# A change to a kernel

A Trainium2 kernel in raw Bass. Each change is traced through the code before it is run; then its result is given, and at the end why.

## The inputs

From the reference program:

~~~python
D_MODEL = 1024
BATCH = 1
SEQ = 256
DEPTH = 2
CHUNK = 64
Q_BLOCK = 128
ROPE_BASE = 10000.0
EPS = 1e-6
MLA_HEADS = 8
MLA_NOPE = 64
MLA_ROPE = 32
MLA_V = 64
MLA_Q_LORA = 256
MLA_KV_LORA = 128
FOX_HEADS = 8
FOX_DIM = 64
RET_HEADS = 4
RET_QK = 256
RET_V = 512
N_GROUPS = 4
EXPERTS_PER_GROUP = 8
N_EXPERTS = N_GROUPS * EXPERTS_PER_GROUP
TOP_K = 2
D_EXPERT = 512
MOE_BLOCK = 128
N_EVEN = (DEPTH + 1) // 2
N_ODD = DEPTH // 2
EVEN_IN = MLA_Q_LORA + MLA_KV_LORA + MLA_ROPE + 3 * FOX_HEADS * FOX_DIM + FOX_HEADS
EVEN_MIX = MLA_HEADS * MLA_V + FOX_HEADS * FOX_DIM
ODD_IN = 2 * RET_HEADS * RET_QK + 2 * RET_HEADS * RET_V
ODD_MIX = RET_HEADS * RET_V
kernel_name = 'hybrid_mla_fox_retention_hmoe'
_drawn_inputs = setup_inputs
def setup_inputs(seed: int = 0) -> dict:
    key = jax.random.key(seed)
    ks = jax.random.split(key, 24)
    nrm = lambda k, shape, fan_in: jax.random.normal(k, shape, jnp.float32) * (fan_in ** -0.5)
    gain = lambda k, shape: 1.0 + 0.02 * jax.random.normal(k, shape, jnp.float32)
    return {
        'x': jax.random.normal(ks[0], (BATCH, SEQ, D_MODEL), jnp.float32),
        'ln_mix_e': gain(ks[1], (N_EVEN, D_MODEL)),
        'w_in_e': nrm(ks[2], (N_EVEN, D_MODEL, EVEN_IN), D_MODEL),
        'ln_q_e': gain(ks[3], (N_EVEN, MLA_Q_LORA)),
        'w_uq_e': nrm(ks[4], (N_EVEN, MLA_Q_LORA, MLA_HEADS * (MLA_NOPE + MLA_ROPE)), MLA_Q_LORA),
        'ln_kv_e': gain(ks[5], (N_EVEN, MLA_KV_LORA)),
        'w_ukv_e': nrm(ks[6], (N_EVEN, MLA_KV_LORA, MLA_HEADS * (MLA_NOPE + MLA_V)), MLA_KV_LORA),
        'b_f_e': 3.0 + 0.5 * jax.random.normal(ks[7], (N_EVEN, FOX_HEADS), jnp.float32),
        'w_out_e': nrm(ks[8], (N_EVEN, EVEN_MIX, D_MODEL), EVEN_MIX),
        'ln_mix_o': gain(ks[9], (N_ODD, D_MODEL)),
        'w_in_o': nrm(ks[10], (N_ODD, D_MODEL, ODD_IN), D_MODEL),
        'w_out_o': nrm(ks[11], (N_ODD, ODD_MIX, D_MODEL), ODD_MIX),
        'ln_ffn': gain(ks[12], (DEPTH, D_MODEL)),
        'w_rg': nrm(ks[13], (DEPTH, D_MODEL, N_GROUPS), D_MODEL),
        'b_rg': 0.01 * jax.random.normal(ks[14], (DEPTH, N_GROUPS), jnp.float32),
        'w_re': nrm(ks[15], (DEPTH, D_MODEL, N_EXPERTS), D_MODEL),
        'b_re': 0.01 * jax.random.normal(ks[16], (DEPTH, N_EXPERTS), jnp.float32),
        'w_gate': nrm(ks[17], (DEPTH, N_EXPERTS, D_MODEL, D_EXPERT), D_MODEL),
        'w_up': nrm(ks[18], (DEPTH, N_EXPERTS, D_MODEL, D_EXPERT), D_MODEL),
        'w_down': nrm(ks[19], (DEPTH, N_EXPERTS, D_EXPERT, D_MODEL), D_EXPERT),
        'ln_f': gain(ks[20], (D_MODEL,)),
    }
def setup_inputs(seed=0):
    import zlib
    import numpy as np
    out = dict(_drawn_inputs(seed))
    spreads = {}
    factors = {'ln_q_e': 3.503, 'ln_f': 8.715, 'b_rg': 3.245, 'b_re': 3.544}
    for name, (base, spread) in spreads.items():
        noise = np.random.default_rng([zlib.crc32(name.encode()), seed]).standard_normal(out[name].shape)
        drawn = base * np.exp(spread * noise) if base else spread * noise
        out[name] = __import__('jax').numpy.asarray(drawn.astype(out[name].dtype))
    for name, factor in factors.items():
        out[name] = (out[name] * factor).astype(out[name].dtype)
    return out
~~~

## The kernel

This version passes the check below. Parts that the changes do not touch are left out, as marked.

~~~python
import concourse.bass as bass
from concourse import mybir
from contextlib import ExitStack
import numpy as np
F32 = mybir.dt.float32
F32R = mybir.dt.float32r
I32 = mybir.dt.int32
ACT = mybir.ActivationFunctionType
ALU = mybir.AluOpType
AX = mybir.AxisListType
P = 128
SEQ = 256
TC = SEQ // P
D = 1024
DC = D // P
# ... lines 16 to 18 left out
QK = NOPE + ROPE
# ... lines 20 to 23 left out
RH, RQK, RV = 4, 256, 512
GROUPS, PER, EXPERTS, DE = 4, 8, 32, 512
NR = GROUPS + EXPERTS
SLOTS = 32
ROUNDS = SEQ // SLOTS
RING = 11
UNIT = 4096
EVEN_UNITS, ODD_UNITS = 7, 16
BODY_UNITS = 3 * PER
# ... lines 33 to 47 left out
    def done(self, name):
        assert self.names[self.next] == name, (name, self.names[self.next])
        self.next += 1
        return 1
    def at(self, name):
        return self.names.index(name) + 1
# ... lines 54 to 87 left out
def build(nc, x_in, ln_mix_e, w_in_e, ln_q_e, w_uq_e, ln_kv_e, w_ukv_e, b_f_e, w_out_e,
# ... lines 89 to 91 left out
    with ctx:
        def sb(name, shape, dt=F32):
            return ctx.enter_context(nc.sbuf_tensor(name, shape, dt))
        def sem(name):
            return ctx.enter_context(nc.semaphore(name))
        base = (nc.sbuf_base + 31) // 32 * 32
        AT_A = RING * UNIT
        NA = 4696
        AT_XN = AT_A + NA
        AT_CONST = AT_XN + TC * D
        AT_SMALL = AT_CONST + 384
# ... lines 103 to 105 left out
        def at(floats, name, shape, dt=F32):
            return nc.alloc_sbuf_tensor_at(name, shape, dt, offset=base + 4 * floats)[tuple(slice(None) for _ in shape)]
        ring = at(0, "ring", [P, RING, UNIT])
        xn = at(AT_XN, "xn", [P, TC, D])
        const = at(AT_CONST, "const", [P, NFIXED])
        small = at(AT_SMALL, "small", [P, 1008])
        def C(name, rows=P):
# ... lines 113 to 148 left out
        gain_o = at(9 * UNIT + 2048, "gain_odd", [P, D])
        vr = at(9 * UNIT + 3072, "vr", [P, TC, RV])
        sg = at(10 * UNIT, "sg", [P, TC, RV])
        yr = at(10 * UNIT + 1024, "yr", [P, TC, RV])
        yh = at(10 * UNIT + 2048, "y_high", [P, TC, 4, P], F32R)
        yl = at(10 * UNIT + 3072, "y_low", [P, TC, 4, P], F32R)
        xg = at(AT_A, "xg", [P, DC, 4 * SLOTS])
        sel = at(AT_A + 1024, "sel", [P, TC, PER, SLOTS])
        gsel = at(AT_A + 1536, "gsel", [P, TC, PER, SLOTS])
        act_g = at(AT_A + 2048, "act_g", [P, P])
        hid = at(AT_A + 2176, "hid", [P, P])
        hidT = at(AT_A + 2304, "hidT", [P, 4, SLOTS])
        ye = at(AT_A + 2432, "ye", [P, D])
        gT = at(AT_A + 3456, "gT", [P, SEQ])
        asg = at(AT_A + 3712, "asg", [P, TC, GROUPS, PER])
        gates = at(AT_A + 3776, "gates", [P, TC, EXPERTS])
        place = at(AT_A + 3840, "place", [P, TC, EXPERTS])
# ... lines 166 to 171 stand in the diff
        ones = cut(1)
        all_ones = ones.broadcast_to([P, P])
# ... lines 174 to 179 left out
        std = cut(2)
        rstd = cut(2)
# ... lines 182 to 215 left out
        total = ctx.enter_context(nc.psum_tensor("total", [P, TC, D], F32))
        acc = [total[:, i // 2, (i % 2) * 512:(i % 2 + 1) * 512] for i in range(4)]
        wk = [ctx.enter_context(nc.psum_tensor(f"wk{i}", [P, 512], F32)) for i in range(4)]
# ... lines 219 to 222 left out
        gain_in = [sem(f"gain{b}_loaded") for b in range(2)]
# ... lines 224 to 228 left out
        moe_here = [[sem(f"moe{l}_slot{s}_loaded") for s in range(RING)] for l in range(2)]
# ... lines 230 to 235 left out
        act_s = sem("act_steps")
        dve_s = sem("dve_steps")
# ... lines 238 to 241 left out
        rounds_set = [sem(f"rounds{l}_set") for l in range(2)]
        stored = sem("out_stored")
# ... lines 244 to 250 stand in the diff
        odd_drained = [sem(f"odd_bank{b}_drained") for b in range(4)]
        O = {n: sem(f"o_{n}") for n in ("qT_done", "kT_done", "v_done", "sT_done", "sg_done", "y_done", "yT_done",
                                        "sq_done", "std_done",
                                        "ms_done", "rs_done", "ra_done", "yh_done", "out0", "out1")}
        def norm_steps(e):
            chunks = range(TC)
            transposed = [f"{e}:xT{i}" for i in range(4)]
            if e in ("ffn0", "ffn1"):
                return {"pe": transposed, "dve": [f"{e}:xa0", f"{e}:xn0", f"{e}:xa1", f"{e}:xn1", f"{e}:xT3", f"{e}:rs", f"{e}:lg"],
                        "act": [f"{e}:{s}" for s in ("sb0", "ms0", "sa0", "std0", "sb1", "ms1", "xT0", "xT1", "sa1", "xT2", "std1", "xs0", "xs1")]}
# ... lines 261 to 267 stand in the diff
            drains = [[f"{e}:xT{b}" for b in range(k, 4, 2)] for k in range(2)]
            return {"act": act + drains[0], "dve": dve + drains[1], "pe": transposed}
        N = {e: norm_steps(e) for e in ("mix0", "ffn0", "mix1", "ffn1", "fin")}
# ... lines 271 to 277 left out
        PE = Steps(N["mix0"]["pe"] + ["Z0", "Z1", "QF0", "CQ", "CK", "QF1", "QA0", "QB0", "QA1", "QB1",
# ... lines 279 to 286 left out
        A = Steps(N["mix0"]["act"] + ["exh0", "exh1", "Z0", "Z1", "sq4", "std4", "QF0", "CQ", "kpe", "zabs", "zexp", "zln",
                                      "QF1", "QA0", "QB0", "QA1", "QB1", "KN0", "KN2", "VM0", "QT0", "QT2"]
                  + att_act + N["ffn0"]["act"] + router_act(0) + N["mix1"]["act"] + N["ffn1"]["act"] + router_act(1)
                  + N["fin"]["act"])
# ... lines 291 to 296 left out
        V = Steps(N["mix0"]["dve"] + ["exl0", "exl1", "zlog", "ms4", "cqn", "kpe", "CK", "logf",
                                      "rope0", "rope1", "KN1", "KN3", "VM1", "KF0", "QT1", "QT3"] + att_dve
                  + N["ffn0"]["dve"] + router_dve(0) + N["mix1"]["dve"]
                  + N["ffn1"]["dve"] + router_dve(1) + N["fin"]["dve"])
# ... lines 301 to 320 left out
        MOE_UNITS = GROUPS * BODY_UNITS
# ... lines 322 to 350 left out
        def _(sp):
            x_v = x_in.rearrange("b (c p) d -> p (b c) d", p=P)
            for c in range(TC):
                sp.dma_start(x[:, c, :], x_v[:, c, :]).then_inc(x_in_sem[c], 16)
            sp.dma_start(gain_e[:, :], ln_mix_e[0:1, :].broadcast_to([P, D])).then_inc(first_gain_in, 16)
            sp.dma_start(const[:, :], consts[:, 0:NFIXED]).then_inc(const_in, 16)
            w = w_in_e[0].rearrange("(p c) n -> p c n", c=DC)
            sp.dma_start(z_w[:, :, 0:FQ], w[:, :, 0:FQ]).then_inc(even_here[0], 16)
            sp.dma_start(z_w[:, :, FQ:ZC], w[:, :, FQ + 3 * FW:]).then_inc(even_here[0], 16)
            def load_even(u):
                sp.dma_start(wide(1 + u), w[:, :, FQ + u * FW:FQ + (u + 1) * FW]).then_inc(even_here[1 + u], 16)
            load_even(0)
            sp.dma_start(uq_w, w_uq_e[0].rearrange("(c p) n -> p c n", p=P)).then_inc(even_here[4], 16)
            sp.dma_start(ukv_w, w_ukv_e[0]).then_inc(even_here[4], 16)
            load_even(1)
            load_even(2)
            sp.dma_start(masks[:, :], consts[:, NFIXED:]).then_inc(masks_in, 16)
            wo = w_out_e[0].rearrange("(u c p) n -> u p c n", u=2, c=4)
            sp.wait_ge(pe_s, PE.at("Z1"))
            sp.wait_ge(ready, 5)
            sp.dma_start(tall(EVEN_SLOT[6]), wo[1]).then_inc(even_here[6], 16)
            sp.wait_ge(pe_s, PE.at("QF1"))
            sp.dma_start(tall(EVEN_SLOT[5]), wo[0]).then_inc(even_here[5], 16)
            gate_v = w_gate.rearrange("l e (p c) n -> (l e) p (c n)", c=DC)
            up_v = w_up.rearrange("l e (p c) n -> (l e) p (c n)", c=DC)
# ... lines 376 to 383 stand in the diff
                    sp.wait_ge(moe_used[l], u + 1)
                    load_expert_part(l, u)
                sp.wait_ge(rounds_set[l], 1)
                n = sp.value_load(rounds[0:1, l:l + 1], min_val=1, max_val=ROUNDS)
                with sp.If(n > 1):
                    with sp.Fori(1, n) as r:
                        for u in range(MOE_UNITS):
                            before = u + 1 if u >= RING else unit_used(last_unit(l, moe_slot(l, u)))
                            sp.wait_ge(moe_used[l], r * MOE_UNITS + before)
# ... lines 393 to 395 left out
            for u in (0, 1, 2, 3, 4, 5, 6, 8, 7, 9, 10):
                sp.wait_ge(pe_s, PE.at(left_at[u]))
# ... lines 398 to 401 left out
            def load_odd(j):
# ... lines 403 to 409 left out
                elif kind == "wo":
                    sp.dma_start(tall(s), wo2[h]).then_inc(odd_here[s], 16)
                else:
                    first = 2 * RH * RQK + (RH * RV if kind == "g" else 0)
                    sp.dma_start(wide(s), wi[:, :, h * RV + first:(h + 1) * RV + first]).then_inc(odd_here[s], 16)
            def moe0_left(slot):
                sp.wait_ge(moe_used[0], n0 * MOE_UNITS + unit_used(last_unit(0, slot)))
            moe0_left(9)
            sp.dma_start(gain_o[:, :], ln_mix_o[0:1, :].broadcast_to([P, D])).then_inc(gain_in[0], 16)
            for j in range(4):
                moe0_left(odd_parts(j)[1])
                load_odd(j)
                if j == 0:
                    sp.dma_start(odd[:, :], consts_odd).then_inc(odd_in, 16)
# ... lines 424 to 426 left out
            for j in range(4, ODD_UNITS):
                sp.wait_ge(odd_used, 2 + j - 3)
                load_odd(j)
            for u, used in zip(range(3, RING - 1), (13, 14, 15, 15, 16, 16, 16)):
                sp.wait_ge(odd_used, 2 + used)
                load_expert_part(1, u)
            sp.wait_ge(dve_s, V.at("ffn1:xn1"))
            load_expert_part(1, RING - 1)
            n1 = rest_of_experts(1)
            sp.wait_ge(moe_used[1], n1 * MOE_UNITS + unit_used(last_unit(1, 9)))
            sp.dma_start(gain_o[:, :], ln_f[None, :].broadcast_to([P, D])).then_inc(gain_in[0], 16)
# ... lines 438 to 443 stand in the diff
        def _(pool):
            def bcast(ap, n):
# ... lines 446 to 449 left out
            stage_g = ring[:, 0, DC * ZC:DC * (ZC + 2 * GROUPS)].rearrange("p (l n) -> p l n", l=2)
            stage_e = ring[:, 0, DC * (ZC + 2 * GROUPS):DC * (ZC + 2 * NR)].rearrange("p (l n) -> p l n", l=2)
            pool.dma_start(br[:, 0, 0:GROUPS], bcast(b_rg[0:1, :], GROUPS)).then_inc(small_in, 16)
            pool.dma_start(br[:, 1, 0:GROUPS], bcast(b_rg[1:2, :], GROUPS)).then_inc(small_in, 16)
            pool.dma_start(br[:, 0, GROUPS:], bcast(b_re[0:1, :], EXPERTS)).then_inc(small_in, 16)
            pool.dma_start(br[:, 1, GROUPS:], bcast(b_re[1:2, :], EXPERTS)).then_inc(small_in, 16)
# ... lines 456 to 467 left out
            pool.wait_ge(dve_s, V.at("mix0:xn1"))
            pool.dma_start(gain_e[:, :], bcast(ln_ffn[0:1, :], D)).then_inc(gain_in[1], 16)
# ... lines 470 to 493 left out
            pool.wait_ge(dve_s, V.at("mix1:xn1"))
            pool.dma_start(gain_o[:, :], bcast(ln_ffn[1:2, :], D)).then_inc(gain_in[1], 16)
            gating(1)
        @block.tensor
        def _(pe):
            ident = C("ident")
            def every_eighth(v, k):
                return v.rearrange("p (a b) -> p b a", b=DC)[:, k, :]
            def transposed_norm(e):
                for c in range(TC):
                    pe.wait_ge(dve_s, V.at(f"{e}:xn{c}"))
# ... lines 505 to 513 left out
            def tok(c):
                return slice(c * P, (c + 1) * P)
            def split_project(dst, stat, mov, split=None, pieces=2, n=DC, first=True, last_one=True, passed=None):
                for k in range(n):
# ... lines 518 to 525 left out
                    last = nc.tensor.matmul(dst, sl, mh, start=False, stop=(k == n - 1 and last_one),
                                            skip_group_check=True)
# ... lines 528 to 554 left out
            def feature_major(u, m, bank):
                hi, lo = (shaped(part[s_], UNIT, DC) for s_ in even_parts(u))
                cols = slice(m * P, (m + 1) * P)
# ... lines 558 to 662 left out
            def even_out(u, c, hf, first, n):
                hi, lo = (shaped(part[s_], UNIT, 4) for s_ in even_parts(5 + u))
                cols = slice(hf * 512, (hf + 1) * 512)
# ... lines 666 to 672 left out
            def value_rows(c, quarters):
                hi, lo = (shaped(part[s_], UNIT, DC) for s_ in even_parts(3))
                for k in range(2 * quarters[0], 2 * quarters[-1] + 2):
                    if k % 2 == 0:
                        even_half(3)(k // 2)
                    for n, (st, mv) in enumerate(((exh, hi), (exh, lo), (exl, hi))):
                        last = nc.tensor.matmul(acc[2 if c == 0 else 0][:, :], st[:, k, tok(c)], mv[:, k, :],
                                                start=(k == 0 and n == 0), stop=(k == DC - 1 and n == 2),
                                                skip_group_check=True)
# ... lines 682 to 758 left out
            for k in range(1, 3):
                for c in range(TC):
                    for hf in range(2):
                        even_out(1, c, hf, k, 1)
# ... lines 763 to 765 left out
            def experts(l):
                m = M[l]
                e_ = f"ffn{l}"
                transposed_norm(e_)
                pe.wait_ge(ready, 5)
                for c in range(TC):
# ... lines 772 to 780 stand in the diff
                nc.tensor.matmul(wk[2][:, 0:32], all_ones, a_[0], start=True, stop=False)
                nc.tensor.matmul(wk[2][:, 0:32], all_ones, a_[1], start=False, stop=True).then_inc(pe_s, PE.done(f"ct{l}"))
# ... lines 783 to 785 left out
                keep_running(2)
                for n in ("y_ready", "combined"):
# ... lines 788 to 791 left out
                with pe.Fori(0, nr) as r:
                    for i in range(GROUPS):
                        it = r * GROUPS + i
# ... lines 795 to 809 stand in the diff
                            quad = e // 4
                            if e % 4 == 0:
                                pe.wait_ge(m["g_copied"], it * 2 + (quad + 1))
                                for half in range(2):
                                    b = wk[2 - half]
                                    for k in range(4):
                                        for c in range(TC):
                                            last = nc.tensor.matmul(
                                                b[:, k * P:(k + 1) * P], every_eighth(xn[:, c, :], 4 * half + k),
                                                sel[:, c, 4 * quad:4 * quad + 4, :].rearrange("p e s -> p (e s)"),
# ... lines 820 to 822 left out
                            def up_or_gate(part):
                                here(3 * e + part)
                                w_ = wide(moe_slot(l, i * BODY_UNITS + 3 * e + part))
                                for k in range(DC):
                                    if part == 0 and e % 4 == 0 and k % 4 == 0:
                                        pe.wait_ge(m[f"xg_copied{k // 4}"], it * 2 + (quad + 1))
# ... lines 829 to 834 left out
                            if e % 4 == 0:
                                pe.wait_ge(m["gsel_ready"], it + 1)
                                for c in range(TC):
                                    last = nc.tensor.matmul(
# ... lines 839 to 845 stand in the diff
                            pe.sem_inc(moe_used[l], 1)
                            here(3 * e + 2)
# ... lines 848 to 853 stand in the diff
                                                            start=(k == 0), stop=(k == 3))
# ... lines 855 to 861 stand in the diff
            pe.sem_inc(odd_used, 2)
            def fill(name, hp):
# ... lines 864 to 866 left out
            def parts(kind, hp):
                j = ODD_ORDER.index((kind, hp))
                hi, lo = (shaped(part[s_], UNIT, 4 if kind == "wo" else DC) for s_ in odd_parts(j))
# ... lines 870 to 874 left out
            def qk(hp, between=None):
                hi, lo, quarter = parts("qk", hp)
                for j, name in enumerate("qk"):
                    b, f = fill(name, hp)
                    for m_ in range(2):
                        if between and (j, m_) == (1, 1):
                            between(hp - 1)
                        cols = slice(j * RQK + m_ * P, j * RQK + (m_ + 1) * P)
# ... lines 883 to 913 left out
            def turn(hp):
# ... lines 915 to 920 left out
            def out_proj(hp):
                hi, lo, quarter = parts("wo", hp)
                for c in range(TC):
                    pe.wait_ge(O["yT_done"], (2 * hp + c + 1))
                    for hf in range(2):
                        cols = slice(hf * 512, (hf + 1) * 512)
# ... lines 927 to 946 left out
        def _(act):
# ... lines 948 to 953 left out
            def preload(function):
                k = warmed[0]
                warmed[0] += 1
                nc.scalar.activation(warm[:, 1 + k:2 + k], warm[:, 0:1], function)
            def root_mean(e, c, junk):
                src = x[:, c, :] if e == "mix0" else total[:, c, :]
# ... lines 960 to 966 left out
            def norm_stats(e, arrived):
                for c in range(TC):
                    arrived(c)
                    root_mean(e, c, xn[:, c, :])
                    root(e, c)
# ... lines 972 to 983 left out
            def high(u_slot, h_slot, n, first, done, pieces=2, which=None):
                for i in range(pieces) if which is None else (which,):
                    if i == 0:
                        first()
                    cols = slice(i * n // pieces, (i + 1) * n // pieces)
# ... lines 989 to 1001 left out
            norm_stats("mix0", lambda c: act.wait_ge(x_in_sem[c], 16))
# ... lines 1003 to 1045 left out
            for c in range(TC):
                for i, name in enumerate(("QA", "QB")):
                    act.wait_ge(pe_s, PE.at(f"{name}{c}"))
                    nc.scalar.activation(q_tok[:, c, i * 384:(i + 1) * 384], wk[banks[f"{name}{c}"]][:, 0:384], ACT.Copy,
                                         scale=QK ** -0.5).then_inc(act_s, A.done(f"{name}{c}"))
# ... lines 1051 to 1078 left out
            for a in range(16):
                if a == 3:
# ... lines 1081 to 1085 left out
                    nc.scalar.activation(vf[:, 0, :], acc[2], ACT.Copy).then_inc(act_s, A.done("VF0"))
# ... lines 1087 to 1096 left out
            def experts(l, arrived):
# ... lines 1098 to 1100 left out
                def upper_squares(c):
                    arrived(c)
                    if c:
                        act.wait_ge(act_s, A.at(f"{e_}:sa0"))
# ... lines 1105 to 1134 left out
                preload(ACT.Silu)
                act.wait_ge(rounds_set[l], 1)
                nr = act.value_load(rounds[0:1, l:l + 1], min_val=1, max_val=ROUNDS)
                with act.Fori(0, nr) as r:
                    for i in range(GROUPS):
                        it = r * GROUPS + i
                        for e in range(PER):
                            n_ = it * PER + e
                            if e % 4 == 0:
                                act.wait_ge(m["gath_ready"], it * 4 + (e // 2 + 1))
                                nc.scalar.activation(xg[:, 0:4, :],
                                                     wk[2][:, :].rearrange("p (c s) -> p c s", c=4), ACT.Copy
                                                     ).then_inc(m["xg_copied0"], 1)
                            act.wait_ge(m["gu_ready"], n_ + 1)
# ... lines 1149 to 1162 stand in the diff
                h_slot, s_ = odd_parts(j)
                def first():
                    here = sum(32 if ODD_ORDER[n][0] == "qk" else 16 for n in range(j % 4, j + 1, 4))
                    act.wait_ge(odd_here[s_], here)
                    if j < 2:
                        act.wait_ge(moe_used[0], nr0 * MOE_UNITS + unit_used(last_unit(0, h_slot)))
                    else:
                        act.wait_ge(odd_used, j + 1)
                high(s_, h_slot, UNIT, first, odd_high, 4)
            odd_high_of(0)
# ... lines 1173 to 1179 stand in the diff
                root_mean("mix1", c, yr[:, :, :].rearrange("p c n -> p (c n)"))
                act.wait_ge(act_s, A.at(f"mix1:sa{c}"))
            nc.scalar.activation(std, ss, ACT.Sqrt, scale=1.0 / D, bias=eps[:, 0:1]
                                 ).then_inc(act_s, A.done("mix1:std"))
            preload(ACT.Silu)
# ... lines 1185 to 1188 left out
            def values(hp):
                for c in range(TC):
                    b, d = got(f"v{c}", hp)
                    act.wait_ge(dve_s, V.at("mix1:rs"))
                    ins = nc.scalar.activation(vr[:, c, :], b[:, :], ACT.Copy, scale=row_r2[:, c:c + 1])
# ... lines 1194 to 1196 left out
            def gate(hp):
                for c in range(TC):
                    b, d = got(f"g{c}", hp)
                    nc.scalar.activation(sg[:, c, :], b[:, :], ACT.Silu, scale=row_r[:, c:c + 1]).then_inc(d, 1)
                    act.wait_ge(d, (odd_use(f"g{c}", hp)[1] + 2))
                    act.sem_inc(O["sg_done"], 1)
            def stats(hp):
# ... lines 1204 to 1208 left out
                nc.scalar.activation(std, ms, ACT.Sqrt).then_inc(O["std_done"], 1)
# ... lines 1210 to 1220 left out
            for h in range(RH):
# ... lines 1222 to 1224 left out
                if h < RH - 1:
                    odd_high_of(4 * h + 5)
                    odd_high_of(4 * h + 6)
                    values(h + 1)
                    odd_high_of(4 * h + 7)
# ... lines 1230 to 1237 stand in the diff
            def link(ins):
                links[0] += 1
                ins.then_inc(chain_v, 1)
                dve.wait_ge(chain_v, links[0])
            tt, ts, stt = nc.vector.tensor_tensor, nc.vector.tensor_scalar, nc.vector.scalar_tensor_tensor
            def norm(e, arrived, gain, gain_loaded, loads=1):
                for c in range(TC):
                    arrived(c)
                    dve.wait_ge(act_s, A.at(f"{e}:std{c}"))
# ... lines 1247 to 1262 stand in the diff
                    nc.vector.tensor_copy(xnT[:, 4:8, c * P:(c + 1) * P],
                                          wk[2 * c + 1][:, :].rearrange("p (k t) -> p k t", k=4)
                                          ).then_inc(dve_s, V.done(f"{e}:xT{2 * c + 1}"))
            def drain(dst, name, src):
                dve.wait_ge(pe_s, PE.at(name))
                nc.vector.tensor_copy(dst, src).then_inc(dve_s, V.done(name))
            def low(u_slot, h_slot, n, highs, done, pieces=2, which=None):
                for i in range(pieces) if which is None else (which,):
                    cols = slice(i * n // pieces, (i + 1) * n // pieces)
                    highs(i)
                    tt(part[u_slot][:, cols], ring[:, u_slot, cols], part[h_slot][:, cols].bitcast(F32), ALU.subtract
                       ).then_inc(done, 1)
            def even_low_of(u, pieces=2, which=None):
                h_slot, u_slot = even_parts(u)
                low(u_slot, h_slot, UNIT, lambda i: dve.wait_ge(even_high, split_before(u) + i + 1), even_low, pieces,
# ... lines 1278 to 1286 left out
            norm("mix0", lambda c: dve.wait_ge(x_in_sem[c], 16), gain_e, first_gain_in)
            drain_xT("mix0")
# ... lines 1289 to 1300 left out
            ts(lat[:, :, 1], lat[:, :, 1], 1.0 / KV_LORA, EPS, ALU.mult, ALU.add).then_inc(dve_s, V.done("ms4"))
# ... lines 1302 to 1331 left out
            stt(logf, zlog, 0.0, zabs, ALU.min, ALU.subtract).then_inc(dve_s, V.done("logf"))
# ... lines 1333 to 1343 left out
            drain(kfT[:, 0:2, :], "KF0", two(acc[0]))
# ... lines 1345 to 1403 left out
            def experts(l, arrived):
                m = M[l]
                e_ = f"ffn{l}"
                for c in range(TC):
                    arrived(c)
                    if c == 0:
                        dve.wait_ge(gain_in[1], 16 * (l + 1))
                    for hf, name in enumerate(("xa", "xn")):
                        if hf:
                            dve.wait_ge(act_s, A.at(f"{e_}:sb{c}"))
                        cols = slice(hf * 512, (hf + 1) * 512)
# ... lines 1415 to 1420 left out
                nc.vector.reciprocal(rstd, std).then_inc(dve_s, V.done(f"{e_}:rs"))
# ... lines 1422 to 1452 left out
                tt(asg, tmp, group_of(oh4), ALU.mult).then_inc(dve_s, V.done(f"asg{l}"))
# ... lines 1454 to 1458 left out
                nc.vector.reciprocal(p1, sg4).then_inc(dve_s, V.done(f"share{l}"))
# ... lines 1460 to 1463 left out
                ts(rounds[0:1, l:l + 1], more, 1.0, None, ALU.add).then_inc(rounds_set[l], 1)
# ... lines 1465 to 1478 left out
                with dve.Fori(0, nr) as r:
                    for i in range(GROUPS):
                        it = r * GROUPS + i
                        dve.wait_ge(m["sel_ready"], it + 1)
                        dve.wait_ge(pool_s, G.at(f"gates{l}"))
                        for c in range(TC):
                            gt = gates[:, c, i * PER:(i + 1) * PER][:, :, None].broadcast_to([P, PER, SLOTS])
                            ins = tt(gsel[:, c], sel[:, c], gt, ALU.mult)
                        ins.then_inc(m["gsel_ready"], 1)
                        for e in range(PER):
                            n_ = it * PER + e
                            if e % 4 == 0:
                                dve.wait_ge(m["gath_ready"], it * 4 + (e // 2 + 2))
# ... lines 1492 to 1497 stand in the diff
                            tt(hid.rearrange("p (c q) -> p q c", c=4), by4(wk[0][:, P:2 * P]), by4(act_g), ALU.mult
                               ).then_inc(m["hid_done"], 1)
                            dve.wait_ge(m["hid_done"], n_ + 2)
                            nc.vector.transpose(hidT.rearrange("p k s -> p (k s)"), hid).then_inc(m["hidT_ready"], 1)
                            if e % 4 == 0:
                                dve.wait_ge(m["g_ready"], it * 2 + (e // 4 + 1))
                                dve.wait_ge(m["combined"], it * 2 + (e // 4 + 1))
# ... lines 1505 to 1514 stand in the diff
                                       ).then_inc(m["place_moved"], 1)
                                    dve.wait_ge(m["place_moved"], r + 1)
                                choose((i + 1) % GROUPS)
                return lambda c: dve.wait_ge(m["combined0" if c == 0 else "combined"], nr * (GROUPS * 2) + c)
            summed = experts(0, lambda c: dve.wait_ge(pe_s, PE.at(f"OUT0:{c}")))
            def odd_low_of(j, which=None):
                h_slot, s_ = odd_parts(j)
                low(s_, h_slot, UNIT, lambda n: dve.wait_ge(odd_high, (4 * j + n + 1)), odd_low, 4, which)
            dve.wait_ge(gain_in[0], 16)
            for c in range(TC):
                summed(c)
                tt(xn[:, c, :], total[:, c, :], gain_o[:, :], ALU.mult).then_inc(dve_s, V.done(f"mix1:xn{c}"))
# ... lines 1527 to 1531 left out
            dve.wait_ge(act_s, A.at("mix1:std"))
            link(nc.vector.reciprocal(row_r, std))
            tt(row_r2, row_r, row_r, ALU.mult).then_inc(dve_s, V.done("mix1:rs"))
# ... lines 1535 to 1542 left out
            def rotate(hp):
                for j, (name, dst) in enumerate((("q", qT), ("k", kT))):
                    b, d = got(name, hp)
                    src = b[:, :].rearrange("p (m t) -> p m t", m=2)
                    tt(ra, src, cosT, ALU.mult).then_inc(O["ra_done"], 1)
                    tt(rb, src, sinT, ALU.mult).then_inc(d, 1)
# ... lines 1549 to 1554 left out
            def decay(hp):
                dec = odd[:, 512 + 384 * hp:512 + 384 * (hp + 1)]
                for s in range(2):
                    b, d = got(f"S{s}", hp)
                    w_ = SEQ - s * P
                    tt(sT[:, s * SEQ:s * SEQ + w_], b[:, 0:w_], dec[:, s * SEQ:s * SEQ + w_], ALU.mult).then_inc(d, 1)
                    dve.wait_ge(d, (odd_use(f"S{s}", hp)[1] + 2))
                    dve.sem_inc(O["sT_done"], 1)
            def finish(hp):
                dve.wait_ge(O["sq_done"], (2 * hp + 2))
                link(tt(ms, ss, row_r2, ALU.mult))
                ts(ms, ms, 1.0 / RV, EPS, ALU.mult, ALU.add).then_inc(O["ms_done"], 1)
                dve.wait_ge(O["std_done"], (hp + 1))
                link(nc.vector.reciprocal(rstd, std))
                tt(rstd, rstd, row_r, ALU.mult).then_inc(O["rs_done"], 1)
                dve.wait_ge(O["rs_done"], (hp + 1))
                for c in range(TC):
                    dve.wait_ge(O["sg_done"], (2 * hp + c + 1))
                    b, d = got(f"O{c}", hp)
                    stt(yr[:, c, :], b[:, :], rstd[:, c:c + 1], sg[:, c, :], ALU.mult, ALU.mult).then_inc(d, 1)
# ... lines 1575 to 1590 left out
            for h in range(RH):
# ... lines 1592 to 1594 left out
                if h < RH - 1:
                    rotate(h + 1)
                    odd_low_of(4 * h + 5)
                    odd_low_of(4 * h + 6)
                    decay(h + 1)
# ... lines 1600 to 1606 stand in the diff
    import concourse.bacc as _bacc
    from concourse.bass_utils import run_bass_kernel_spmd as _run
    nc = _bacc.Bacc("TRN2", target_bir_lowering=False, num_devices=1)
# ... lines 1610 to 1618 left out
~~~

## The check

Each version is built for the chip and then run in the instruction-level simulator with its race detector on. The run must end, and the outputs must be finite and agree with the reference within bounds. A version can fail by a data race, a semaphore race, a deadlock, NaN or inf, wrong values, a read of memory that it has not written, or a refusal by the build. The simulator fills memory that was never written with NaN and refuses most reads of bytes that still belong to an earlier tile. The race detector takes semaphore waits and drains, with what follows from them, as order. Queue order serves between TensorE's matmuls and transposes, except in the row-tile case below; on another engine it does not order a compute instruction's write after an earlier compute instruction's read, whatever the distance. It also counts as data races, when nothing orders them, two engines on one PSUM bank and 32-partition quadrant, reads included; two matmuls from different row tiles of one tiling mode into one bank and quadrant; and two Pool instructions in which different Q7 cores both read or both write the same 16 partitions, the cores being counted from each operand's start partition. A wait on an engine's compute instruction covers its earlier compute instructions. Most reads of SBUF or PSUM bytes last written under another tensor's name are refused, padding included.

## Change 1, to the kernel above

~~~diff
--- before.py
+++ after.py
@@ -166,6 +166,8 @@
         tmp = at(AT_A + 3904, "tmp", [P, TC, GROUPS, PER])
         best = at(AT_A + 3968, "best", [P, 2, TC, GROUPS, PER])
         rest = at(AT_A + 4096, "rest", [P, TC, GROUPS, PER])
+        y_last = at(AT_A + 4160, "y_last", [P, SEQ])
+        g_last = at(AT_A + 4416, "g_last", [P, SEQ])
         cut = Cut(small)
         wr = cut(2 * DC * NR, "p (l c n) -> p l c n", l=2, c=DC)
         br = cut(2 * NR, "p (l n) -> p l n", l=2)
@@ -244,7 +246,7 @@
         def moe_sems(l):
             names = ("sel_ready", "gath_ready", "xg_copied0", "xg_copied1", "gu_ready", "silu_done", "hid_done",
                      "hidT_ready", "y_ready", "y_copied", "g_ready", "g_copied", "combined0",
-                     "combined", "place_moved", "gsel_ready")
+                     "combined", "place_moved", "gsel_ready", "g_last_ready", "g_last_copied", "last_half_here", "last_half_combined")
             return {n: sem(f"m{l}_{n}") for n in names}
         M = [moe_sems(0), moe_sems(1)]
         odd_filled = [sem(f"odd_bank{b}_filled") for b in range(4)]
@@ -261,7 +263,7 @@
             act = sum([[f"{e}:sa{c}", f"{e}:std{c}"] for c in chunks], [])
             dve = [f"{e}:xn{c}" for c in chunks]
             if e == "fin":
-                return {"act": act, "dve": dve}
+                return {"act": act + ["fin:half1"], "dve": [f"fin:{s}" for s in ("u0", "u1", "r0", "xn0", "r1", "xn1")]}
             if e == "mix1":
                 return {"pe": transposed, "dve": [f"{e}:{s}" for s in ("xn0", "xn1", "xl0", "xl2", "xl1", "xl3", "rs")],
                         "act": [f"{e}:xh{b}" for b in range(4)] + [f"{e}:sa0", f"{e}:sa1", f"{e}:std"]}
@@ -376,8 +378,12 @@
             down_v = w_down.rearrange("l e (p c) n -> (l e) p (c n)", c=4)
             def load_expert_part(l, u):
                 s = moe_slot(l, u)
-                v = (gate_v, up_v, down_v)[u % 3]
-                sp.dma_start(ring[:, s, :], v[l * EXPERTS + u // 3]).then_inc(moe_here[l][s], 16)
+                v = (gate_v, up_v, down_v)[u % 3][l * EXPERTS + u // 3]
+                if u < MOE_UNITS - 1:
+                    sp.dma_start(ring[:, s, :], v).then_inc(moe_here[l][s], 16)
+                else:
+                    sp.dma_start(ring[:, s, 0:UNIT // 2], v[:, 0:UNIT // 2]).then_inc(moe_here[l][s], 16)
+                    sp.dma_start(ring[:, s, UNIT // 2:], v[:, UNIT // 2:]).then_inc(M[l]["last_half_here"], 16)
             def rest_of_experts(l):
                 sp.sem_inc(moe_used[l], RING)
                 for u in range(RING, MOE_UNITS):
@@ -438,6 +444,8 @@
             out_v = out.rearrange("b (c p) d -> p (b c) d", p=P)
             for c in range(TC):
                 sp.wait_ge(dve_s, V.at(f"fin:xn{c}"))
+                if c == 1:
+                    sp.wait_ge(act_s, A.at("fin:half1"))
                 sp.dma_start(out_v[:, c, :], x[:, c, :]).then_inc(stored, 16)
             sp.wait_ge(stored, 32)
         @block.gpsimd
@@ -772,9 +780,9 @@
                     normed(e_, c)
                     last = project(wk[0][:, c * 64:c * 64 + NR], lambda k: xnT[:, k, tok(c)], lambda k: wr[:, l, k, :])
                 last.then_inc(pe_s, PE.done(f"lg{l}"))
-                def keep_running(n):
+                def keep_running(n, b=wk[3]):
                     for _ in range(n):
-                        nc.tensor.matmul(wk[3][:, :], ident, small[:, 0:512], start=True, stop=True)
+                        nc.tensor.matmul(b[:, :], ident, small[:, 0:512], start=True, stop=True)
                 keep_running(3)
                 pe.wait_ge(dve_s, V.at(f"asg{l}"))
                 a_ = [asg[:, c, :, :].rearrange("p g j -> p (g j)") for c in range(TC)]
@@ -795,15 +803,39 @@
                         def here(idx):
                             u = i * BODY_UNITS + idx
                             pe.wait_ge(moe_here[l][moe_slot(l, u)], r * (16 * slot_loads(u)) + 16 * (u // RING + 1))
-                        def combine(quad):
-                            pe.wait_ge(m["y_copied"], (it * PER + 4 * quad) * 2 + 9)
+                        def combine(quad, experts_=4):
+                            pe.wait_ge(m["y_copied"], (it * PER + 4 * quad) * 2 + (1 + 2 * experts_))
                             pe.wait_ge(m["g_copied"], it * 2 + (quad + 2))
+                            rows = slice(0, 32 * experts_)
                             for c in range(TC):
                                 for hf in range(2):
-                                    last = nc.tensor.matmul(acc[2 * c + hf][:, :], gT[:, tok(c)],
-                                                            ye[:, hf * 512:(hf + 1) * 512],
+                                    last = nc.tensor.matmul(acc[2 * c + hf][:, :], gT[rows, tok(c)],
+                                                            ye[rows, hf * 512:(hf + 1) * 512],
                                                             start=False, stop=False, skip_group_check=True)
-                                last.then_inc(m["combined0" if c == 0 else "combined"], 1)
+                                if experts_ == 4:
+                                    last.then_inc(m["combined0" if c == 0 else "combined"], 1)
+                        def spread_last_gates():
+                            for c in range(TC):
+                                for j in range(4):
+                                    last = nc.tensor.matmul(wk[1][32 * j:32 * j + 32, tok(c)], gsel[:, c, PER - 1, :],
+                                                            ident, start=True, stop=True)
+                            last.then_inc(m["g_last_ready"], 1)
+                        def combine_last():
+                            pe.wait_ge(m["y_copied"], (it * PER + PER) * 2 + 1)
+                            pe.wait_ge(m["g_last_copied"], r + 1)
+                            for turn in range(2):
+                                if turn:
+                                    pe.wait_ge(m["last_half_combined"], r * 4 + 4)
+                                for c in range(TC):
+                                    for j in ((c + turn) % 2, (c + turn) % 2 + 2):
+                                        rows = slice(32 * j, 32 * j + 32)
+                                        last = nc.tensor.matmul(
+                                            acc[2 * c + j // 2][:, (j % 2) * 256:(j % 2 + 1) * 256], g_last[rows, tok(c)],
+                                            y_last[rows, :], start=False, stop=False, skip_group_check=True)
+                                        if turn == 0:
+                                            last.then_inc(m["last_half_combined"], 1)
+                                    if turn:
+                                        last.then_inc(m["combined0" if c == 0 else "combined"], 1)
                         pe.wait_ge(m["sel_ready"], it + 1)
                         for e in range(PER):
                             n_ = it * PER + e
@@ -839,7 +871,13 @@
                                         wk[1][:, tok(c)], gsel[:, c, e:e + 4, :].rearrange("p e s -> p (e s)"),
                                         ident, start=True, stop=True)
                                 last.then_inc(m["g_ready"], 1)
+                            final = i == GROUPS - 1 and e == PER - 1
+                            if final:
+                                spread_last_gates()
+                                combine(1, 3)
                             up_or_gate(1).then_inc(m["gu_ready"], 1)
+                            if final:
+                                keep_running(1, wk[2])
                             if e == 4:
                                 combine(0)
                             pe.wait_ge(m["hidT_ready"], n_ + 1)
@@ -848,6 +886,9 @@
                             pe.wait_ge(m["y_copied"], n_ * 2 + 1)
                             wd = tall(moe_slot(l, i * BODY_UNITS + 3 * e + 2))
                             for k in range(4):
+                                if final and k == 2:
+                                    keep_running(1, wk[2])
+                                    pe.wait_ge(m["last_half_here"], r * 16 + 16)
                                 for j in range(4):
                                     last = nc.tensor.matmul(wk[3][32 * j:32 * j + 32, 0:256], hidT[:, k, :],
                                                             wd[:, k, j * 256:(j + 1) * 256],
@@ -855,7 +896,7 @@
                             last.then_inc(m["y_ready"], 1)
                             pe.wait_ge(m["y_ready"], n_ + 2)
                             pe.sem_inc(moe_used[l], 1)
-                        combine(1)
+                        combine(1) if i < GROUPS - 1 else combine_last()
             experts(0)
             transposed_norm("mix1")
             pe.wait_ge(dve_s, V.at("mix1:xl2"))
@@ -1149,14 +1190,21 @@
                             act.wait_ge(m["hid_done"], n_ + 1)
                             nc.scalar.activation(act_g, wk[0][:, 0:P], ACT.Silu
                                                  ).then_inc(m["silu_done"], 1)
+                            final = i == GROUPS - 1 and e == PER - 1
+                            if final:
+                                preload(ACT.Sqrt)
                             act.wait_ge(m["y_ready"], n_ + 2)
                             if e % 4 == 0:
                                 act.wait_ge(m["combined"], it * 2 + (e // 4 + 1))
                             q = slice(32 * (e % 4), 32 * (e % 4) + 32)
-                            for j in range(2):
-                                last = nc.scalar.activation(ye[q, j * 256:(j + 1) * 256],
-                                                            wk[3][32 * j:32 * j + 32, 0:256], ACT.Copy)
-                            last.then_inc(m["y_copied"], 1)
+                            if final:
+                                nc.scalar.activation(y_last[0:64, :], wk[3][0:64, 0:256], ACT.Copy
+                                                     ).then_inc(m["y_copied"], 1)
+                            else:
+                                for j in range(2):
+                                    last = nc.scalar.activation(ye[q, j * 256:(j + 1) * 256],
+                                                                wk[3][32 * j:32 * j + 32, 0:256], ACT.Copy)
+                                last.then_inc(m["y_copied"], 1)
                 return nr, lambda c: act.wait_ge(m["combined0" if c == 0 else "combined"], nr * (GROUPS * 2) + c)
             nr0, summed = experts(0, lambda c: act.wait_ge(pe_s, PE.at(f"OUT0:{c}")))
             def odd_high_of(j):
@@ -1173,7 +1221,6 @@
             for b in range(4):
                 act.sem_inc(odd_drained[b], 1)
             high_xT("mix1")
-            preload(ACT.Sqrt)
             act.wait_ge(dve_s, V.at("mix1:xn1"))
             summed(1)
             for c in range(TC):
@@ -1230,8 +1277,10 @@
                     stats(h + 1)
                     gate(h + 1)
             _, summed = experts(1, lambda c: act.wait_ge(O[f"out{c}"], RH))
-            preload(ACT.Sqrt)
             norm_stats("fin", summed)
+            act.wait_ge(dve_s, V.at("fin:r1"))
+            nc.scalar.activation(x[:, 1, 512:], x[:, 1, 512:], ACT.Copy, scale=rstd[:, 1:2]
+                                 ).then_inc(act_s, A.done("fin:half1"))
         @block.vector
         def _(dve):
             links = [0]
@@ -1247,16 +1296,8 @@
                     link(nc.vector.reciprocal(rstd[:, c:c + 1], std[:, c:c + 1]))
                     if c == 0:
                         dve.wait_ge(gain_loaded, 16 * loads)
-                    if e == "fin":
-                        for hf in range(2):
-                            cols = slice(hf * 512, (hf + 1) * 512)
-                            last = stt(x[:, c, cols], total[:, c, cols], rstd[:, c:c + 1], gain[:, cols],
-                                       ALU.mult, ALU.mult)
-                        last.then_inc(dve_s, V.done(f"{e}:xn{c}"))
-                    else:
-                        src = x[:, c, :] if e == "mix0" else total[:, c, :]
-                        stt(xn[:, c, :], src, rstd[:, c:c + 1], gain[:, :],
-                            ALU.mult, ALU.mult).then_inc(dve_s, V.done(f"{e}:xn{c}"))
+                    stt(xn[:, c, :], x[:, c, :], rstd[:, c:c + 1], gain[:, :],
+                        ALU.mult, ALU.mult).then_inc(dve_s, V.done(f"{e}:xn{c}"))
             def drain_xT(e):
                 for c in range(TC):
                     dve.wait_ge(pe_s, PE.at(f"{e}:xT{2 * c + 1}"))
@@ -1492,6 +1533,10 @@
                                 nc.vector.tensor_copy(xg[:, 4:8, :],
                                                       wk[1][:, :].rearrange("p (c s) -> p c s", c=4)
                                                       ).then_inc(m["xg_copied1"], 1)
+                            final = i == GROUPS - 1 and e == PER - 1
+                            if final:
+                                dve.wait_ge(m["g_last_ready"], r + 1)
+                                nc.vector.tensor_copy(g_last, wk[1][:, 0:SEQ]).then_inc(m["g_last_copied"], 1)
                             dve.wait_ge(m["silu_done"], n_ + 1)
                             dve.wait_ge(m["y_ready"], n_ + 1)
                             by4 = lambda a: a.rearrange("p (q c) -> p q c", c=4)
@@ -1505,10 +1550,13 @@
                                 nc.vector.tensor_copy(gT, wk[1][:, 0:SEQ]).then_inc(m["g_copied"], 1)
                             dve.wait_ge(m["y_ready"], n_ + 2)
                             q = slice(32 * (e % 4), 32 * (e % 4) + 32)
-                            for j in range(2, 4):
-                                last = nc.vector.tensor_copy(ye[q, j * 256:(j + 1) * 256],
-                                                             wk[3][32 * j:32 * j + 32, 0:256])
-                            last.then_inc(m["y_copied"], 1)
+                            if final:
+                                nc.vector.tensor_copy(y_last[64:P, :], wk[3][64:P, 0:256]).then_inc(m["y_copied"], 1)
+                            else:
+                                for j in range(2, 4):
+                                    last = nc.vector.tensor_copy(ye[q, j * 256:(j + 1) * 256],
+                                                                 wk[3][32 * j:32 * j + 32, 0:256])
+                                last.then_inc(m["y_copied"], 1)
                             if e == 5:
                                 if i == GROUPS - 1:
                                     ts(place[:, :, :], place[:, :, :], float(SLOTS), None, ALU.subtract
@@ -1600,7 +1648,17 @@
                     odd_low_of(4 * h + 7)
                     finish(h + 1)
             summed = experts(1, lambda c: dve.wait_ge(O[f"out{c}"], RH))
-            norm("fin", summed, gain_o, gain_in[0], 2)
+            dve.wait_ge(gain_in[0], 32)
+            for c in range(TC):
+                summed(c)
+                tt(x[:, c, :], total[:, c, :], gain_o[:, :], ALU.mult).then_inc(dve_s, V.done(f"fin:u{c}"))
+            for c in range(TC):
+                dve.wait_ge(act_s, A.at(f"fin:std{c}"))
+                nc.vector.reciprocal(rstd[:, c:c + 1], std[:, c:c + 1]).then_inc(dve_s, V.done(f"fin:r{c}"))
+                dve.wait_ge(dve_s, V.at(f"fin:r{c}"))
+                cols = slice(0, 1024 if c == 0 else 512)
+                ts(x[:, c, cols], x[:, c, cols], rstd[:, c:c + 1], None, ALU.mult
+                   ).then_inc(dve_s, V.done(f"fin:xn{c}"))
 _INS = ['x', 'ln_mix_e', 'w_in_e', 'ln_q_e', 'w_uq_e', 'ln_kv_e', 'w_ukv_e', 'b_f_e', 'w_out_e', 'ln_mix_o', 'w_in_o',
         'w_out_o', 'ln_ffn', 'w_rg', 'b_rg', 'w_re', 'b_re', 'w_gate', 'w_up', 'w_down', 'ln_f']
 def kernel(**inputs):
~~~

### Trace

1. Hunks in order.
- `y_last` at AT_A+4160, `g_last` at AT_A+4416, both [P, 256] fp32.
- Four new semaphores per layer.
- New "fin" step lists for act and dve.
- Unit 95 (last `down` weight) loaded in two halves; the second increments `last_half_here`.
- The store of chunk 1 also waits for `fin:half1`.
- `keep_running` takes a bank.
- `combine` takes an expert count; new `spread_last_gates` (wk[1]) and `combine_last` (acc banks).
- For i=3, e=7: spread, `combine(1, 3)`, dummy matmuls into wk[2], half wait at k=2.
- Act: `preload(ACT.Sqrt)` moves into the loop; copy wk[3][0:64] to `y_last`; final scale of `x[:, 1, 512:]`.
- Dve: `norm` simplified; copies to `g_last` and `y_last[64:P]`; final norm rewritten.

2. Space and names. `rest` holds 2·4·8 = 64 floats and ends at 4160. `g_last` ends at 4416+256 = 4672, below NA = 4696, so `xn` is untouched. `y_last` is written in rows 0:64 by act and 64:128 by dve, `g_last` whole by dve, each before `combine_last` passes its waits. What layer-1 tensors share these bytes is in lines left out. The semaphore count grows by 8; the total cannot be formed from printed lines.

3. Split load. MOE_UNITS = 96, so only u=95 splits: i=3, e=7, part 2. `moe_here` still gets one 16 per load, so `here` counts stand. `tall` views the slot as [P, 4, 1024]; k=0,1 read floats 0:2048, k=2,3 read 2048:4096, behind `last_half_here >= r*16+16`: 16 in round 0, 32 in round 1. The next round's load waits for `moe_used` at 96+96, after this round's use, so the count is unambiguous.

4. `spread_last_gates` overwrites wk[1][:, 0:256]. Is the last reader done? That reader is `tensor_copy(gT, wk[1][:, 0:SEQ])` at e=4. Dve increments `y_copied` at e=4 after it, and PE at e=6 waits `y_copied >= n_*2+1` = 61 in round 0 (n_=30), which needs both copies of expert 29. A wait on a later dve instruction covers the gT copy. Output partitions start at 0, 32, 64, 96, all from row tile 0, and no accumulation is open in that bank. The dve read waits `g_last_ready >= r+1`. Inside the loop the next writer, the gather of the next round, comes after `combine_last`, which waits `g_last_copied`.

5. `combine(1, 3)` at it=3: `y_copied >= (24+4)*2+7 = 63`. The passing wait `n_*2+1` implies a start value of 1, so 63 means experts 0..30 are copied; rows 0:96 of `ye` hold experts 28..30. Those copies need only `y_ready` of e=6, issued earlier. `g_copied >= 6+3 = 9` is met at e=4. No increments are made. Does the missing increment block anyone? Waits on `combined` at e%4==0 need `it*2+e//4+1`: 8 at it=3, e=4, given by `combine(1)` of it=2 and `combine(0)` counts as before; 9 at it=4, e=0, given by `combine_last` at turn 1, c=1, which completes after `combine(1, 3)` since matmuls complete in program order (the Trainium skill, PSUM). Per round each of the two semaphores still gains 8.

6. `keep_running(1, wk[2])` writes wk[2] while act might read it. The act read is the `xg` copy at e=4, and PE waited `xg_copied0` then. Nothing else reads wk[2] until the next gather, which starts with its own `start`. Closed by `pe.wait_ge(m[f"xg_copied{k // 4}"], ...)`.

7. `combine_last`, banks. `total` is [P, 2, 1024] fp32, four banks, acc[i] one each. Turn 0: c=0 has j=0 into acc[0] cols 0:256 and j=2 into acc[1] cols 0:256; c=1 has j=1 into acc[2] cols 256:512 and j=3 into acc[3] cols 256:512. Four row tiles, four banks. Turn 1: j=1→acc[0], j=3→acc[1], j=0→acc[2], j=2→acc[3], each bank now from another row tile. The Trainium skill, PSUM, says different row tiles must not reach one bank together. `last_half_combined >= r*4+4` needs all four turn-0 increments (4, then 8), which closes it. Across rounds, turn 1 of round 0 wrote acc[0] from row tile 1 and turn 0 of round 1 writes from row tile 0; PE meanwhile waits `y_copied` values whose act producers waited `combined >= 9`, the last turn-1 matmul.

8. Row tiles against full-array combines. `combine(1, 3)` (K=96, rows from 0) and turn 0 (K=32) share banks. PE waits `y_ready >= n_+2` = 33 on a later matmul, which covers `combine(1, 3)`. After turn 1, the next `combine(0)` is behind the same chain as step 7.

9. Values. wk[3] partitions 32j hold output columns j·256 for the 32 slots; `y_last` keeps that layout. `g_last` rows 32j hold the transposed gates of expert 7, four copies. Column block j of chunk c lands at acc[2c + j//2] offset (j%2)·256, each (c, j) once. `start=False` adds where earlier matmuls set the bits; the `start=True` writes inside the loop go to wk banks only. Act reads quadrants 0–1 of wk[3], dve 2–3, as separate quadrants. Rewrites in round 1: `y_last` and `g_last` writers follow the `combined >= ...` waits of their own engines at it=4, e=0.

10. `preload`. Two calls leave, two enter; the Fori body is traced once per layer, so `warmed` counts are the same. The old calls carried no waits. With more than one round the same `warm` column is written again; act waits on `hid_done` of later experts, which follows `silu_done` of later act instructions, and that covers the earlier write. A Silu after Sqrt needs a table load; the Trainium skill, ScalarE: Activation LUTs, says the back end places one before each activation that needs it, and warns that a missing set gives wrong values.

11. Final norm, the PSUM side. Act runs `root_mean("fin", c, xn[:, c, :])` with `src = total[:, c, :]` after `arrived(c)` only. The removed `stt` read `total` after `dve.wait_ge(act_s, A.at(f"{e}:std{c}"))`, so after act's read. The new `tt(x[:, c, :], total[:, c, :], gain_o[:, :], ...)` waits for `gain_in[0] >= 32` and `summed(c)` only. Both engines wait on the same `combined0 >= nr*8`, then both read banks acc[0], acc[1] on all four quadrants. Can act be held behind dve? `norm_stats` shows no dve wait; the body of `root_mean` is left out, but `fin:u0` and `fin:u1` are new names and no printed line waits on them. The mix1 norm shows the needed order: `act.wait_ge(dve_s, V.at("mix1:xn1"))` before `root_mean`. Two engines reading one bank and quadrant count as a race, for c=0 and again c=1.

12. Remaining. `ts` on `x[:, c]` waits `fin:r{c}`, covering `fin:u`. Act's half waits `fin:r1`, disjoint columns from dve's 0:512. The store waits both. No cycle: `std` needs only `combined`.

13. Weighing. The expert loop closes at steps 3–10. Step 11 leaves act and dve unordered on acc[0] and acc[1] on every schedule. The forecast is a PSUM data race in the final norm.

Verdict before the run: it fails with a data race (chance of passing: 9 in 100).

### Result

The version failed with a data race.

~~~text
PsumBankConflict: PSUM bank conflict (core 0): Activation READ(total) and the earlier DVE READ(total) both use PSUM bank 0, partitions 0-31, and nothing orders them: the earlier instruction is DVE instruction #706 and engine Activation is only synchronized with DVE instructions through #705.
Prior Instruction I-13517 : DVE TensorTensor wait:S[m1_combined0]>=R[DVE_tmp_13514] out=[dt.float32@x_69_set:[[2048, 128], [1, 1024]]] in=[dt.float32@total_set:[[2048, 128], [1, 1024]], dt.float32@gain_odd_90_set:[[1024, 128], [1, 1024]]] op=AluOpType.mult  update:S[dve_steps]++1
Current Instruction I-11717 : ACT Activation wait:S[m1_combined0]>=R[Activation_tmp_11714] out=[dt.float32@xn_50_set:[[2048, 128], [1, 1024]], dt.float32@small_52_set+657:[[1008, 128], [1, 1]]] in=[dt.float32@total_set:[[2048, 128], [1, 1024]], 0, 1, 0] func=ActivationFunctionType.Square  update:S[act_steps]++1
~~~

## Trying a fix

Step 11 found this. DVE instruction #706, the `tt` of `fin:u0`, and the Activation Square of `root_mean` both wait on `m1_combined0` and read `total`, bank 0; Activation's order reaches only #705. The repair must order `fin:u{c}` before `root_mean` for both chunks.

~~~diff
--- before.py
+++ after.py
@@ -1278,5 +1278,5 @@
                     gate(h + 1)
             _, summed = experts(1, lambda c: act.wait_ge(O[f"out{c}"], RH))
-            norm_stats("fin", summed)
+            norm_stats("fin", lambda c: (summed(c), act.wait_ge(dve_s, V.at(f"fin:u{c}"))))
             act.wait_ge(dve_s, V.at("fin:r1"))
             nc.scalar.activation(x[:, 1, 512:], x[:, 1, 512:], ACT.Copy, scale=rstd[:, 1:2]
~~~

Each Square now starts after the DVE product on its chunk's two banks, while `fin:u1` next to the first Square uses other banks. DVE issues both products before waiting for `fin:std0`, so no cycle arises. Step names and counts stay as they are, and no space is added. The remaining risk is a fault later in the final norm or store that the early stop hid; the printed waits there look complete. Chance of passing: 88 in 100.

The patched version passed the check.

The run confirms that ordering each Square behind its chunk's product removes the race and that no later fault was hidden; the patched version was not run on a chip. It cures the fault for both chunks and keeps the whole change. It gives up ACT's independence of the gain load: `fin:u0` follows `dve.wait_ge(gain_in[0], 32)`, so the squares now follow it too. The try's "must order `fin:u{c}` before `root_mean`" is too strong: either order removes the race, and a product that waits for its chunk's `std`, as the old `stt` did, would be ordered as well.

## Why change 1 failed

The check and the Trainium skill, PSUM, give the rule: two engines may not use one bank and 32-partition quadrant unordered, reads included. Before the change DVE's `stt` on `total` followed `dve.wait_ge(act_s, A.at(f"{e}:std{c}"))`, which put it behind ACT's read.

A chip is harmed when the reads overlap: that page reports `PSUM_COLLISION` and wrong data for a ScalarE read against a VectorE read.

The trace in hindsight. Step 11 decided it; `root_mean`'s body is left out, but the message shows what its Square waits on. Its chunk 1 pair was not reported; the patched version orders it through `fin:u1`.

Step 6 overreaches in "Nothing else reads wk[2] until the next gather": after layer 0's last round PE writes layer 1's counts to `wk[2][:, 0:32]` before any gather, and their reader is in lines left out, so the statement can hold only inside the loop. Its "starts with its own `start`" is unsupported, since the gather's flags are left out.

Steps 2, 5 and 9 leaned on left-out lines (shared bytes, semaphore start values, earlier bit-setting). The patched version keeps the expert-loop hunks and passes, so the checker found no fault in what steps 2 to 10 cover in the rounds that these inputs ran; the number of rounds is not shown, so the arguments about a second round may be untested.

To carry over. When a change moves a PSUM access ahead of a wait, list every other engine that reads or writes the same bank and quadrant. A shared wait on the producer releases both engines together and does not order them.
